# A change to a kernel

A Trainium2 kernel in raw Bass. Each change is traced through the code before it is run; then its result is given, and at the end why.

## The inputs

From the reference program:

~~~python
D_MODEL = 1024
BATCH = 1
SEQ = 512
DEPTH = 1
HEAD_DIM = 64
N_ATTN_HEADS = 8
N_HGRN_HEADS = 8
ATTN_WIDTH = N_ATTN_HEADS * HEAD_DIM
HGRN_WIDTH = N_HGRN_HEADS * HEAD_DIM
MIX_WIDTH = ATTN_WIDTH + HGRN_WIDTH
IN_PROJ_WIDTH = 3 * ATTN_WIDTH + 4 * HGRN_WIDTH
DILATED_CONFIGS = ((128, 1), (512, 4), (2048, 16))
ATTN_BLOCK = 128
HGRN_CHUNK = 32
N_GROUPS = 4
EXPERTS_PER_GROUP = 8
N_EXPERTS = N_GROUPS * EXPERTS_PER_GROUP
EXPERT_TOP_K = 2
D_EXPERT = 512
MOE_BLOCK = 128
EPS = 1e-6
DEPTH_2 = 2
GRID_W = 64
CTX_LEN = 256
N_EVEN = (DEPTH_2 + 1) // 2
N_ODD = DEPTH_2 // 2
D_FF = 4 * D_MODEL
N_MOD = 6
F32 = jnp.float32
MLA_HEADS = 8
MLA_NOPE = 64
MLA_ROPE = 32
MLA_V = 64
MLA_QK = MLA_NOPE + MLA_ROPE
MLA_Q_RANK = 3 * D_MODEL // 8
MLA_KV_RANK = D_MODEL // 4
ROPE_THETA = 10000.0
Q_BLOCK = 128
GLA_HEADS = 4
GLA_DK = 64
GLA_DV = 128
GLA_GATE_RANK = 16
GLA_GATE_NORM = 16.0
GLA_CHUNK = 64
GDN_HEADS = 8
GDN_DK = 64
GDN_DV = 128
GDN_CONV = 3
GDN_CHUNK = 64
def setup_inputs(seed=0):
    out = dict(first_inputs(seed))
    for name, value in second_inputs(seed + 1).items():
        if name != "x":
            out[name + "_2"] = value
    return out
def setup_inputs(seed=0):
    import zlib
    import numpy as np
    out = dict(_drawn_inputs(seed))
    spreads = {}
    factors = {'b_group': 4.838,
     'b_router': 4.939,
     'norm1_w_2': 2.678,
     'mla_q_norm_2': 8.0,
     'mla_w_uq_2': 3.189,
     'mla_kv_norm_2': 8.0,
     'gla_gate_bias_2': 8.0,
     'gla_o_norm_2': 7.632,
     'gdn_o_norm_2': 27.261,
     'norm2_w_2': 5.972}
    for name, (base, spread) in spreads.items():
        noise = np.random.default_rng([zlib.crc32(name.encode()), seed]).standard_normal(out[name].shape)
        drawn = base * np.exp(spread * noise) if base else spread * noise
        out[name] = jnp.asarray(drawn.astype(out[name].dtype))
    for name, factor in factors.items():
        out[name] = (out[name] * factor).astype(out[name].dtype)
    return out
~~~

## The kernel

This version passes the check below. Parts that the changes do not touch are left out, as marked.

~~~python
from contextlib import ExitStack
import numpy as np
import concourse.bass as bass
from concourse import mybir
class Parts:
    pass
P = 128
D = 1024
KT = D // P
S = 512
CTX = 256
TT = S + CTX
# ... lines 13 to 15 left out
FP = mybir.dt.float32
# ... lines 17 to 50 left out
    mult = ((dist >= 0) & (dist <= 128)) * 1.0 + ((dist >= 0) & (dist % 4 == 0)) + ((dist >= 0) & (dist % 16 == 0))
# ... lines 52 to 84 left out
def setup(nc, ctx, d):
    E = Parts()
    E.nc, E.d = nc, d
    E.ps = ctx.enter_context(nc.psum_tensor("ps", [P, 8 * BANK], FP))
    E.bank = lambda b, w=BANK, p=P: E.ps[0:p, b * BANK:b * BANK + w]
    E.hT = ctx.enter_context(nc.sbuf_tensor("hT", [P, KT, TT], FP))
    E.aT = ctx.enter_context(nc.sbuf_tensor("aT", [P, KT, TT], FP))
    E.vcol = ctx.enter_context(nc.sbuf_tensor("vcol", [P, 256], FP))
    E.base = ctx.enter_context(nc.sbuf_tensor("base", [P, 3 * P + 32], FP))
    E.ident, E.ones, E.blk64 = (E.base[:, i * P:(i + 1) * P] for i in range(3))
    E.fold = E.base[:, 3 * P:3 * P + 32]
    E.mod = ctx.enter_context(nc.sbuf_tensor("mod", [P, 2, 6 * KT, 2], FP))
    E.nw = ctx.enter_context(nc.sbuf_tensor("norm_weights", [P, 2, 2, KT, 2], FP))
    E.v = lambda name, i: E.vcol[:, VEC_AT[name] + i:VEC_AT[name] + i + 1]
    def sem(name):
        return nc.alloc_semaphore(name=name)
# ... lines 101 to 115 stand in the diff
            def _(sp):
                sp.dma_start(E.base[:], d["cst"][:, 0:3 * P + 32]).then_inc(base_in, 16)
                for t in range(4):
# ... lines 119 to 126 stand in the diff
                for u in range(8):
                    t, half = u // 2, u % 2
                    if half == 0:
                        pe.wait_ge(x_in[t], 16)
                    if u >= 6:
                        pe.wait_ge(x_dve if half else x_act, 1)
                    for i in range(4):
                        k = 4 * half + i
                        last = pe.transpose(E.bank(u % 6)[:, i * P:(i + 1) * P], xr[:, t, k * P:(k + 1) * P], E.ident)
                    last.then_inc(x_turned, 1)
                pe.wait_ge(vec_in, 32)
                for i in range(2):
                    last = pe.transpose(E.bank(7)[:, i * P:i * P + rows[i]], vrow[0:rows[i], i, :], E.ident[0:rows[i], 0:rows[i]])
                last.then_inc(vec_turned, 1)
# ... lines 141 to 153 stand in the diff
                for t in range(4):
                    act.wait_ge(x_in[t], 16)
                    act.activation(sq[:, t, :], xr[:, t, :], ACT.Square, accum_out=total[:, t:t + 1]).then_inc(squared, 1)
                    act.wait_ge(x_turned, 2 * t + 1)
                    act.activation(E.hT[:, 0:4, t * P:(t + 1) * P], E.bank(2 * t % 6).rearrange("p (k n) -> p k n", k=4), ACT.Copy).then_inc(x_act, 1)
                act.wait_ge(squared, 4)
# ... lines 160 to 168 stand in the diff
                    dve.wait_ge(x_turned, 2 * t + 2)
                    dve.tensor_copy(E.hT[:, 4:8, t * P:(t + 1) * P], E.bank((2 * t + 1) % 6).rearrange("p (k n) -> p k n", k=4)).then_inc(x_dve, 1)
                dve.wait_ge(base_in, 16)
                dve.wait_ge(rooted, 2)
                for t in range(4):
                    dve.tensor_scalar(diag[:, t, :], E.ident, rstd[:, t:t + 1], None, ALU.mult).then_inc(diagonal, 1)
                dve.wait_ge(vec_turned, 1)
                dve.tensor_copy(E.vcol[:, 0:N_VEC], E.bank(7, N_VEC))
def ring_of(E, c, name, ws, slots=2, at_once=True, room=None, early=0):
# ... lines 178 to 180 left out
    G.slots, G.ring = slots, c.enter_context(E.nc.sbuf_tensor(f"{name}_ring", [P, slots, width], FP)) if room is None else room
# ... lines 182 to 196 left out
class Squares:
    def __init__(self, E, name, T):
        self.E, self.T = E, T
        self.squared, self.added = E.sem(f"{name}_squared"), E.sem(f"{name}_squares_added")
# ... lines 201 to 206 left out
    def square(self, act, n):
        if n >= 2:
            act.wait_ge(self.added, max(1, n - 2))
        act.activation(self.square_of(self.E, n, self.T), self.E.hT[:, n, 0:self.T], ACT.Square).then_inc(self.squared, 1)
# ... lines 211 to 218 left out
class Normed:
    def __init__(self, E, c, name, T, scale, shift):
        sb = lambda n: c.enter_context(E.nc.sbuf_tensor(f"{name}_{n}", [P, KT, T], mybir.dt.float32r))
        self.E, self.T, self.scale, self.shift = E, T, scale, shift
        self.segs = [(0, S)] + ([(S, T)] if T > S else [])
        self.high, self.low = sb("x_high"), sb("x_low")
        self.summed, self.rooted, self.scaled, self.x_high, self.x_low = (E.sem(f"{name}_{x}") for x in (
            "summed", "rooted", "scaled", "x_high", "x_low"))
    def sums(self, pe):
        E = self.E
# ... lines 229 to 232 left out
    def root(self, act):
        E, rstd = self.E, Squares.sum_of(self.E, self.T)
        act.preload_act_table_set("natural_log_exp_and_others")
        act.wait_ge(self.summed, 1)
        act.activation(rstd, E.ps[:, 6 * BANK:6 * BANK + self.T], ACT.Ln, scale=1.0 / D, bias=EPS).then_inc(self.rooted, 1)
        act.wait_ge(self.rooted, 1)
        act.activation(rstd, rstd, ACT.Exp, scale=-0.5).then_inc(self.rooted, 1)
# ... lines 240 to 244 left out
    def lows(self, dve):
        E, rstd, ns = self.E, Squares.sum_of(self.E, self.T), len(self.segs)
        def scale(k):
            for s, (a, b) in enumerate(self.segs):
                dve.scalar_tensor_tensor(out=E.aT[:, k, a:b], in0=E.hT[:, k, a:b], scalar=self.scale(k, s), in1=rstd[:, a:b],
                                         op0=ALU.mult, op1=ALU.mult).then_inc(self.scaled, 1)
        dve.wait_ge(self.rooted, 2)
        scale(0)
        for k in range(KT):
            if k + 1 < KT:
                scale(k + 1)
            for s, (a, b) in enumerate(self.segs):
                dve.wait_ge(self.x_high, ns * k + s + 1)
                last = dve.scalar_tensor_tensor(out=self.low[:, k, a:b], in0=E.aT[:, k, a:b], scalar=self.shift(k, s),
                                                in1=self.high[:, k, a:b].bitcast(FP), op0=ALU.add, op1=ALU.subtract)
            last.then_inc(self.x_low, 1)
class NormedOpening(Normed):
# ... lines 262 to 264 left out
        pass
    def highs(self, act):
# ... lines 267 to 283 stand in the diff
        self.roots, self.weights = roots, c.enter_context(E.nc.sbuf_tensor(f"{name}_weights", [P, KT], FP))
        (self.copied, self.ctx_rooted, self.ctx_scaled, self.ctx_high, self.logged, self.squared_root, self.first_root, self.ratio,
         self.second_log, self.second_root, self.joint, self.weighed, self.whole, self.latent_out) = (E.sem(f"{name}_{x}") for x in (
             "copied", "ctx_rooted", "ctx_scaled", "ctx_high", "logged", "squared_root", "first_root", "ratio", "second_log",
# ... lines 288 to 290 left out
        self.both, self.ctx_root = at(7), E.aT[:, 7, S:TT]
    def sums(self, pe):
        E = self.E
        pe.wait_ge(self.copied, 1)
        for row, bank in ((0, 4), (64, 5)):
            last = pe.matmul(E.bank(bank), E.ones[row:row + 1, :], self.sums_out[row:row + 1, :], start=True, stop=True)
# ... lines 297 to 303 stand in the diff
        act.activation(self.ctx_root, self.ctx_root, ACT.Exp, scale=-0.5).then_inc(self.ctx_rooted, 1)
        act.wait_ge(self.summed, 1)
        act.activation(self.log, E.bank(4), ACT.Ln, scale=1.0 / D, bias=EPS).then_inc(self.logged, 1)
        act.wait_ge(self.logged, 1)
        act.activation(self.inverse, self.log, ACT.Exp, scale=-1.0).then_inc(self.squared_root, 1)
        act.activation(self.roots, self.log, ACT.Exp, scale=-0.5).then_inc(self.first_root, 1)
        act.wait_ge(self.ratio, 1)
        act.activation(self.root2, self.mean, ACT.Ln, scale=1.0 / D, bias=EPS).then_inc(self.second_log, 1)
        act.wait_ge(self.second_log, 1)
        act.activation(self.root2, self.root2, ACT.Exp, scale=-0.5).then_inc(self.second_root, 1)
    def highs(self, act):
# ... lines 315 to 354 stand in the diff
            pool.wait_ge(self.ctx_scaled, k + 1)
            pool.tensor_tensor(self.high[:, k, S:TT], E.aT[:, k, S:TT], self.shift(k, 1).to_broadcast([P, CTX]), ALU.add).then_inc(self.ctx_high, 1)
        pool.wait_ge(self.x_low, KT)
        for k in range(KT):
            pool.tensor_tensor(E.hT[:, k, 0:S], E.hT[:, k, 0:S], self.roots, ALU.mult).then_inc(self.latent_out, 1)
        for k in range(KT):
            pool.wait_ge(self.latent_out, k + 1)
            pool.tensor_tensor(E.hT[:, k, 0:S], E.hT[:, k, 0:S], E.v("norm_f_g", k).to_broadcast([P, S]), ALU.mult).then_inc(self.whole, 1)
def gemm(E, name, jobs, banks=8, split=None, ahead=None, normed=None, squares=None, then_fetch=None, then=None, stream=None):
    nc, sem = E.nc, E.sem
    full = sem(f"{name}_bank_full")
    ends, at = [], 0
# ... lines 367 to 375 left out
    panels, panel_of = [], []
# ... lines 377 to 384 left out
    with ExitStack() as c:
# ... lines 386 to 405 left out
            return [(who, max(n for (w_, n), (j, _) in zip(freed_at, units) if j == job and w_ == who))
                    for who in ("act", "dve") if any(w_ == who and j == job for (w_, _), (j, _) in zip(freed_at, units))]
# ... lines 408 to 413 stand in the diff
                G.fetch(sp)
            if stream:
                stream.fetch(sp, 0)
                stream.fetch(sp, 1)
            for j, job in enumerate(jobs):
                if j < slots:
                    continue
                if stream:
                    for g in stream.fetches(ends[j - slots - 1] if j > slots else 0, ends[j - slots]):
                        stream.fetch(sp, g)
                sp.wait_ge(full, ends[j - slots])
# ... lines 425 to 490 left out
        def part_of_panel(eng, me, p):
            if p >= len(panels):
                return
            j, n0, _, m = panels[p]
            w, high, low = tile(j)[:, :, n0:n0 + m], wh[:, p % parts, :, 0:m], wl[:, p % parts, :, 0:m]
            if me == "act":
                if G.early and p < 2:
                    eng.wait_ge(G.early, 16)
                else:
                    eng.wait_ge(loaded[j % slots], arrived(j))
                if p >= parts:
                    eng.wait_ge(full, panels[p - parts][2])
                eng.activation(high, w, ACT.Copy).then_inc(w_high, 1)
            else:
                eng.wait_ge(w_high, p + 1)
                eng.tensor_tensor(low, w, high.bitcast(FP), ALU.subtract).then_inc(w_low, 1)
        def evacuate(eng, me):
            if normed:
                if twice:
                    if me == "act":
# ... lines 511 to 522 stand in the diff
            elif split:
                part_of_panel(eng, me, 0)
                part_of_x(eng, me)
                part_of_panel(eng, me, 1)
            for u, (j, (_, who, ev, _)) in enumerate(units):
                if stream and me == "act" and u == 1:
                    stream.silu(eng)
                if who == me:
                    eng.wait_ge(full, u + 1)
                    ev(eng, u % banks).then_inc(freed[me], 1)
# ... lines 533 to 560 left out
def feature_unit(E, x, n0, m, t0, t1, who, ev, kt=KT):
# ... lines 562 to 564 left out
def token_unit(E, x, t0, n, who, ev, kt=KT, pick=None):
# ... lines 566 to 577 left out
def norm(E, name, src, dst, kt, width, T, scale, shift=None, segs=None):
    nc, sem = E.nc, E.sem
    segs = segs or [(0, T)]
    parts = [(0, min(T, BANK))] + ([(BANK, T)] if T > BANK else [])
    squared, summed, rooted, scaled = (sem(f"{name}_{x}") for x in ("squared", "summed", "rooted", "scaled"))
    with nc.sbuf_tensor(f"{name}_sq", [P, 2, T], FP) as sq, nc.sbuf_tensor(f"{name}_rstd", [P, T], FP) as rstd, \
# ... lines 584 to 613 left out
def gated_norm(E, name, o, dst, tiles, T, width, summer, scale, gate, gate_T=None):
    nc, sem = E.nc, E.sem
    squared, summed, rooted, scaled = (sem(f"{name}_{x}") for x in ("squared", "summed", "rooted", "scaled"))
    per = -(-T // BANK)
    parts = [(0, min(T, BANK))] + ([(BANK, T)] if T > BANK else [])
    with nc.sbuf_tensor(f"{name}_sq", [P, 2, T], FP) as sq, nc.sbuf_tensor(f"{name}_rstd", [P, tiles, T], FP) as rstd, \
# ... lines 620 to 681 left out
        nc, sem = E.nc, E.sem
        self.E = E
# ... lines 684 to 727 left out
        E, b0 = self.E, VEC_AT["ada_b_2"] + 48 * layer
# ... lines 729 to 738 left out
def attention_and_hgrn(E, room, project):
    nc, d, sem = E.nc, E.d, E.sem
    hT, aT = E.hT, E.aT
    with ExitStack() as c:
        sb = lambda n, s: c.enter_context(nc.sbuf_tensor(n, s, FP))
        qkv = sb("a_qkv", [P, 12, S])
        qT, kT, V = (qkv[:, 4 * i:4 * i + 4] for i in range(3))
        H = Parts()
        H.q, later = sb("h_q", [P, 4, S]), sb("h_rest", [P, 2, KT * S])
# ... lines 748 to 754 stand in the diff
        def group(g, kind, dst, ev):
            units = []
# ... lines 757 to 776 left out
        def forget(n):
            def run(act, ps):
                if n == 0:
                    act.wait_ge(stream.full, FIRST)
# ... lines 781 to 783 left out
        gemm(E, "proj1", [group(0, "f", qT, lambda n: act_copy(qT[:, n, :], scale=-0.125)), group(1, "f", kT, None), by_features(2),
                          followed(group(3, "f", H.q, silu(H.q)), turns(2, V)), by_features(5),
                          followed(group(4, "f", H.f, forget), turns(4, H.i)), group(6, "f", H.gate, silu(H.gate))], banks=7, ahead=ring, normed=normed,
             stream=stream)
        ahead.close()
        stream.rows = sb("ada_rows", [P, 512])
        H.dec, H.attn = sb("hg_dec", [P, 4, S // 32]), sb("dil_o", [P, 4, S])
# ... lines 791 to 797 stand in the diff
    def ev(n, s, a, b):
        def run(dve, ps):
            if gate is None:
                return dve.tensor_tensor(E.hT[:, n, a:b], E.hT[:, n, a:b], ps, ALU.add)
            return dve.scalar_tensor_tensor(out=E.hT[:, n, a:b], in0=ps, scalar=gate(n, s), in1=E.hT[:, n, a:b],
                                            op0=ALU.mult, op1=ALU.add)
        return run
    gemm(E, name, [dict(w=kn(w[:, g * 512:(g + 1) * 512]),
# ... lines 806 to 821 stand in the diff
        sc, pT = sb("dil_sc", [P, 3, 2, 512]), sb("dil_pT", [P, 2, 2, 512])
        neg, tot, inv = sb("dil_neg", [P, n, 2]), sb("dil_tot", [P, n, 2]), sb("dil_inv", [P, n, 2])
        lb, omlb = sb("hg_lb", [P, 4]), sb("hg_omlb", [P, 4])
        L_of = lambda t: (units[t][1] + 1) * P
        group_of = lambda u: FIRST + 2 * (u // 4) + u % 4
        last_of_batch = [u for u in range(n) if units[u][1] < 2 and group_of(u) == stream.BATCH - 1][0]
        with nc.Block() as block:
# ... lines 829 to 839 left out
            def _(pool):
# ... lines 841 to 844 left out
                def low(j):
                    pool.tensor_tensor(H.key[:, j, :], H.key[:, j, :], omlb[:, j:j + 1].to_broadcast([P, S]), ALU.mult).then_inc(key_low, 1)
                def end_keys(j):
                    pool.wait_ge(key_low, j + 1)
                    pool.wait_ge(key_end, j + 1)
                    pool.tensor_tensor(H.k_end[:, j, :], H.k_end[:, j, :], H.key[:, j, :], ALU.mult).then_inc(products, 1)
                def in_keys(j):
                    pool.wait_ge(key_in, j + 1)
                    pool.tensor_tensor(H.k_in_tile(j), H.k_in_tile(j), H.key[:, j, :].rearrange("p (a t) -> p a t", a=2), ALU.mult).then_inc(products, 1)
                def queries(j):
                    pool.wait_ge(b_exp, j + 1)
                    pool.tensor_tensor(H.q[:, j, :], H.q[:, j, :], H.f[:, j, :], ALU.mult).then_inc(products, 1)
                pool.wait_ge(bounds, 4)
                for t in range(n + 2):
# ... lines 859 to 866 left out
                        in_keys(j - 1)
                    if r == 1 and j:
# ... lines 869 to 875 stand in the diff
                            pe.wait_ge(biased, 2 * (t - 1))
                        for h2 in range(2):
                            lo = 64 * h2
                            last = pe.matmul(E.bank(2 * (t % 2) + h2, L_of(t)), qT[lo:lo + 64, j, i * P:(i + 1) * P],
                                             kT[lo:lo + 64, j, 0:L_of(t)], start=True, stop=True)
# ... lines 881 to 894 left out
                    if t >= 3:
# ... lines 896 to 901 left out
                        for k in range(i + 1):
                            for h2 in range(2):
                                h = 2 * j + h2
                                last = pe.matmul(E.ps[64 * h2:64 * h2 + 64, 6 * BANK + i * P:6 * BANK + (i + 1) * P], V[:, k, h * 64:(h + 1) * 64],
                                                 pT[:, u % 2, h2, k * P:(k + 1) * P], start=(k == 0), stop=(k == i), skip_group_check=True)
                        last.then_inc(summed, 1)
                    if t - 2 == last_of_batch:
                        stream.fold(pe, 0)
            @block.scalar
            def _(act):
                act.preload_act_table_set("natural_log_exp_and_others")
# ... lines 913 to 918 stand in the diff
                        if u >= 2:
                            act.wait_ge(summed, u - 1)
# ... lines 921 to 926 left out
                    if t >= 3 and units[t - 3][1] == 3:
                        j = units[t - 3][0]
                        act.wait_ge(summed, t - 2)
                        act.activation(H.attn[:, j, :], E.bank(6), ACT.Copy).then_inc(taken, 1)
                    if t < n:
                        j = t // 4
                        if t % 4 == 0:
                            act.wait_ge(gated, j + 1)
                            act.activation(H.f[:, j, :], H.f[:, j, :], ACT.Ln).then_inc(logged, 1)
                        if t % 4 == 2:
                            act.wait_ge(rest, j + 1)
                            act.activation(H.k_end[:, j, :], H.k_end[:, j, :], ACT.Exp).then_inc(key_end, 1)
                            act.activation(H.dec[:, j, :], H.dec[:, j, :], ACT.Exp).then_inc(dec_exp, 1)
                            act.activation(H.k_in_tile(j), H.f[:, j, :].rearrange("p (a t) -> p a t", a=2), ACT.Exp, scale=-1.0).then_inc(key_in, 1)
                            act.wait_ge(key_in, j + 1)
                            act.activation(H.f[:, j, :], H.f[:, j, :], ACT.Exp).then_inc(b_exp, 1)
# ... lines 943 to 992 left out
def hgrn(E, qkv, H, stream, project):
    nc, d, sem = E.nc, E.d, E.sem
    C, NC = 32, S // 32
    aT = E.aT
# ... lines 997 to 1000 left out
    with ExitStack() as c:
        sb = lambda nm, s: c.enter_context(nc.sbuf_tensor(nm, s, FP))
        mask, dS, decx, AT = sb("hg_mask", [P, P]), sb("hg_dS", [P, 64, NC]), sb("hg_decx", [P, 64, NC]), sb("hg_AT", [P, 2, 2, S])
        sq, rstd, asq, arstd = sb("hg_sq", [P, 2, S]), sb("hg_rstd", [P, 2, S]), sb("dil_sq", [P, 4, S]), sb("dil_rstd", [P, S])
# ... lines 1005 to 1188 left out
                def scale(j):
                    dve.wait_ge(rooted, 2 * j + 2)
                    dve.scalar_tensor_tensor(out=aT[:, 4 + j, 0:S], in0=oT[:, j, :], scalar=E.v("hgrn_norm_g", j), in1=rstd[:, j % 2, :],
                                             op0=ALU.mult, op1=ALU.mult).then_inc(scaled, 1)
# ... lines 1193 to 1229 left out
    nc, d, sem = E.nc, E.d, E.sem
    with ExitStack() as c:
        sb = lambda n, s, dt=FP: c.enter_context(nc.sbuf_tensor(n, s, dt))
# ... lines 1233 to 1240 left out
        summed, rooted, scaled, logits, biased, by_token, v, a, ranked, turned, copied, high = (sem(f"route_{x}") for x in (
            "summed", "rooted", "scaled", "logits", "biased", "by_token", "dve", "act", "ranked", "turned", "copied", "high"))
# ... lines 1243 to 1386 left out
def experts(E, R):
    nc, d, sem = E.nc, E.d, E.sem
    FT = D_EXP // P
    FR = mybir.dt.float32r
    with ExitStack() as c:
        sb = lambda n, s, dt=FP: c.enter_context(nc.sbuf_tensor(n, s, dt))
# ... lines 1393 to 1406 left out
        with nc.Block() as block:
# ... lines 1408 to 1543 left out
            def _(dve):
# ... lines 1545 to 1569 left out
                def turn_(q, par, follow):
                    for n in range(KT):
                        dve.wait_ge(scattered, 8 * q + n + 1)
                        dve.tensor_tensor(E.hT[:, n, 0:S], E.hT[:, n, 0:S], E.bank(4 + n % 4), ALU.add).then_inc(added, 1)
# ... lines 1574 to 1600 left out
        last_in, last_out, squared, square_in = (sem(f"exp_last_{n}") for n in ("scattered", "added", "squared", "square_in"))
        lsq = sg[:].rearrange("p (a n) -> p a n", a=1), hid[:].rearrange("p (a n) -> p a n", a=1)
        bank_of = lambda n: (n + 6) % 8
        with nc.Block() as block:
            @block.tensor
            def _(pe):
# ... lines 1607 to 1609 left out
                for n in range(KT):
                    pe.wait_ge(squared, n + 1)
                    pe.matmul(E.bank(6), sum_w[:, n, :], lsq[n % 2][:, 0, :], start=(n == 0), stop=(n == KT - 1)).then_inc(square_in, 1)
                    if n == 1:
# ... lines 1614 to 1619 stand in the diff
                        act.wait_ge(square_in, n - 1)
                    act.activation(lsq[n % 2][:, 0, :], E.hT[:, n, 0:S], ACT.Square).then_inc(squared, 1)
            @block.vector
            def _(dve):
                for n in range(KT):
                    dve.wait_ge(last_in, n + 1)
                    dve.tensor_tensor(E.hT[:, n, 0:S], E.hT[:, n, 0:S], E.bank(bank_of(n)), ALU.add).then_inc(last_out, 1)
# ... lines 1627 to 1633 left out
    nc, d, sem = E.nc, E.d, E.sem
    with ExitStack() as c:
        sb = lambda n, s, dt=FP: c.enter_context(nc.sbuf_tensor(n, s, dt))
        R = Parts()
        R.wr, R.bias, R.iota, R.before, R.slot = sb("r_w", [P, KT, 36]), sb("r_bias", [36, 1]), sb("r_iota", [P, 8]), sb("r_before", [P, P]), \
# ... lines 1639 to 1654 left out
        room = c.enter_context(E.nc.sbuf_tensor("ring", [P, 2, KT * 512], FP))
# ... lines 1656 to 1659 left out
MW = 256
# ... lines 1661 to 1670 left out
        sb = lambda n: c.enter_context(E.nc.sbuf_tensor(f"{name}_{n}", [P, 2, KT, MW], FR))
        self.high, self.low = sb("w_high"), sb("w_low")
        self.ring, self.loaded = ring.ring[:].rearrange("p s (k n) -> p s k n", k=KT), ring.loaded
# ... lines 1674 to 1688 left out
        ring = ring_of(E, c, "mlp0", [mlp_weight(E, 0, g) for g in range(2)], at_once=False)
# ... lines 1690 to 1703 left out
def output_and_mlp(E, c, layer, T, w, ring, ahead, fetch, follow=None):
    with ExitStack() as c1:
        W = WeightParts(E, c1, f"mlp{layer}", ring)
        with ExitStack() as c2:
            if len(ahead.places) < 2:
                ahead.places.append(c2.enter_context(E.nc.sbuf_tensor(f"wout{layer + 2}_room", [P, 2, KT * MW], FP)))
# ... lines 1710 to 1713 left out
        ring.base = 16 * CHUNKS * D_FF // CHUNKS // MW
# ... lines 1715 to 1727 left out
        ring = ring_of(E, c1, "mlp1", [mlp_weight(E, 1, g) for g in range(2)], at_once=False)
        output_and_mlp(E, c1, 1, S, w, ring, project, ring.fetch)
def mlp(E, layer, T, W, end, ring, next_weights):
    nc, d, sem = E.nc, E.d, E.sem
# ... lines 1732 to 1735 left out
    HT, ST, NT = CW // P, CW // MW, MW // P
# ... lines 1737 to 1740 left out
    with ExitStack() as c:
        sb = lambda n, s, dt=FP: c.enter_context(nc.sbuf_tensor(f"{name}_{n}", s, dt))
        wh, wl, w_high, w_low = W.high, W.low, W.w_high, W.w_low
        normed = Normed(E, c, name, T, lambda k, s: E.nw[:, layer, 1, k, s:s + 1], lambda k, s: E.mod[:, layer, 24 + k, s:s + 1])
        xh, xl, x_low = normed.high, normed.low, normed.x_low
        hh, hl = sb("h_high", [P, HT, T], FR), sb("h_low", [P, HT, T], FR)
        r, sq = sb("relu", [P, NT, T]), sb("square", [P, NT, T])
        (full, relus, squares, h_high, h_low, added) = (sem(f"{name}_{x}") for x in (
            "full", "relu", "squared", "h_high", "h_low", "added"))
        bank = lambda st, n, s, w: E.bank(4 * (st % 2) + 2 * n + s, w)
# ... lines 1751 to 1857 left out
def even_mixer(E, ring, project):
    nc, d, sem = E.nc, E.d, E.sem
    w = d["even_w_in_2"][0]
    aT = E.aT
    segs = [(0, S), (S, TT)]
    with ExitStack() as c:
        sb = lambda n, s: c.enter_context(nc.sbuf_tensor(n, s, FP))
# ... lines 1865 to 1881 left out
        ahead = c.enter_context(ExitStack())
        ring = ring_of(E, ahead, "proj2", ws, at_once=False, early=2 * P)
        ring.pending = True
        normed = NormedTwice(E, ahead, "even", lambda k, s: E.nw[:, 0, 0, k, s:s + 1], lambda k, s: E.mod[:, 0, k, s:s + 1], kpe[:, 0:S])
# ... lines 1886 to 1907 left out
        ], ahead=ring, normed=normed, then_fetch=fetch)
        ahead.close()
        qh, V, X.ukv = sb("mla_q", [P, HEADS, TT]), sb("mla_v", [P, 6, 512]), sb("mla_ukv", [P, 2, HEADS * P])
# ... lines 1911 to 1914 left out
def mla_units(E, qh, kh, V, project):
    nc, sem = E.nc, E.sem
    units = [(j, i, h2, 0 if i < 4 else S) for j in range(4) for i in range(6) for h2 in range(2)]
    n = len(units)
    scored, maxed, exped, inverted, divided, turned, evac_a, evac_v, summed, latent_out, ctx_out = (sem(f"mla_{x}") for x in (
        "scored", "maxed", "exped", "inverted", "divided", "turned", "evac_act", "evac_dve", "summed", "latent_out", "ctx_out"))
    with ExitStack() as c:
        sb = lambda nm, s: c.enter_context(nc.sbuf_tensor(nm, s, FP))
# ... lines 1923 to 2033 left out
def gla_and_queries(E, X, cq, ckv, gq, gk, gv, gg, glow, qh, V, gate_dram):
    nc, d, sem = E.nc, E.d, E.sem
# ... lines 2036 to 2041 left out
    sq, rstd = lambda n: E.aT[:, n, :], lambda n: E.aT[:, 5 + n, :]
    wide = lambda b: E.ps[:, b * BANK:b * BANK + TT]
    with ExitStack() as c:
        sb = lambda n, s: c.enter_context(nc.sbuf_tensor(n, s, FP))
# ... lines 2046 to 2300 left out
                def scale(x, first, count, r, gain):
                    dve.wait_ge(rooted, 2 * r + 2)
                    for k in range(count):
                        dve.scalar_tensor_tensor(out=x[:, k, :], in0=x[:, k, :], scalar=E.v(gain, k), in1=rstd(r), op0=ALU.mult,
                                                 op1=ALU.mult).then_inc(scaled, 1)
# ... lines 2306 to 2365 left out
def keys_and_gates(E, X, ckv, kpe, qh, kh, oT, gate_dram):
    nc, d, sem = E.nc, E.d, E.sem
    segs = [(0, S), (S, TT)]
    sq, rstd, dst = (lambda k: E.aT[:, 6 + k % 2, :]), (lambda k: E.aT[:, k, :]), (lambda k: E.aT[:, 4 + k, :])
    wide = lambda k: E.ps[:, 2 * (k % 2) * BANK:2 * (k % 2) * BANK + TT]
    units = [(h, a, b) for h in range(HEADS) for a, b in segs]
    with ExitStack() as c:
        sb = lambda n, s: c.enter_context(nc.sbuf_tensor(n, s, FP))
        cos, sin, rot, part = sb("cos", [P, S]), sb("sin", [P, S]), sb("rot", [P, 32]), sb("rope_part", [P, 2, S])
        gg = sb("gla_gate_back", [P, 4, TT])
        gated, gate_in, loaded, squared, summed, logged, rooted, scaled, unit, unit_out, swapped, partner, owned, done = (sem(f"kag_{n}") for n in (
# ... lines 2377 to 2451 left out
                def scale(k):
                    dve.wait_ge(rooted, k + 1)
                    dve.scalar_tensor_tensor(out=dst(k), in0=oT[:, k, :], scalar=E.v("gla_o_norm_2", 0), in1=rstd(k), op0=ALU.mult,
                                             op1=ALU.mult).then_inc(scaled, 1)
# ... lines 2456 to 2485 left out
def odd_mixer(E, ring, conv_room, project):
    nc, d, sem = E.nc, E.d, E.sem
    w = d["gdn_w_in_2"][0]
    gate_dram = nc.dram_tensor("gdn_gate", [P, KT, S], FP).ap()
    with ExitStack() as c:
        sb = lambda n, s: c.enter_context(nc.sbuf_tensor(n, s, FP))
# ... lines 2492 to 2503 left out
        normed = Normed(E, c2, "odd", TT, lambda k, s: E.nw[:, 1, 0, k, s:s + 1], lambda k, s: E.mod[:, 1, k, s:s + 1])
# ... lines 2505 to 2507 left out
        gemm(E, "proj3", [dict(w=ws[g],
                               units=[feature_unit(E, E.aT, n * P, P, 0, S, "act", silu(gate[:, 2 * g + n, :]))
                                      for n in range(2)]) for g in range(4)] + [
            dict(w=ws[4], units=[feature_unit(E, E.aT, 0, 32, a, b, "dve", dve_copy(ab[:, a:b]))
                                 for a, b in ((0, S), (S, TT))])],
             ahead=ring, normed=normed, then_fetch=lambda sp: gates.fetch(sp, conv, normed))
        G.kt = own[:, 0:NCH * 256].rearrange("p (c j a n) -> p c j a n", c=NCH, j=2, a=2)
        G.S = own[:, NCH * 256:NCH * 256 + 2048].rearrange("p (i n) -> p i n", i=2)
# ... lines 2516 to 2525 left out
        self.E, self.U, self.eye, self.loaded = E, U, eye, E.sem("delta_cst")
        self.lev = E.hT[:, 0:LEVELS, S:S + P]
    def fetch(self, sp):
        E = self.E
# ... lines 2530 to 2536 left out
        self.E, self.G, self.gate, self.ab, self.gate_dram = E, G, gate, ab, gate_dram
# ... lines 2538 to 2540 left out
        self.loaded, self.stored, self.spread, self.cum, self.a, self.v = (E.sem(f"gates_{n}") for n in ("loaded", "stored", "spread", "cum", "act", "dve"))
        self.raw = E.bank(6, 16 * NCH).rearrange("p (s z i n) -> p s z i n", s=NCH, z=2, i=2)
        self.prm_bank = E.bank(6)[:, 16 * NCH:16 * NCH + 16]
        bank = lambda at, n: E.bank(7)[:, at:at + n]
# ... lines 2545 to 2547 left out
        E, d = self.E, self.E.d
# ... lines 2549 to 2573 left out
        E, G = self.E, self.G
# ... lines 2575 to 2634 left out
def short_conv(E, w, q, k, vc, xh, xl, ring, own, gates, constants):
    nc, d, sem = E.nc, E.d, E.sem
# ... lines 2637 to 2639 left out
    sq, rstd = ([own[:, at + TT * i:at + TT * i + TT] for i in range(2)] for at in (3072, 3072 + 2 * TT))
    squared, summed, rooted, used, turned, keys_out = (sem(f"l2_{x}") for x in ("squared", "summed", "rooted", "used", "turned", "keys_out"))
    loaded, ring = ring.loaded, ring.ring[:].rearrange("p s (k n) -> p s k n", k=KT)
    with ExitStack() as c:
        sb = lambda n, s: c.enter_context(nc.sbuf_tensor(n, s, FP))
# ... lines 2645 to 2808 left out
def delta(E, G, O, room, more, gate_dram, project, constants):
    nc, d, sem = E.nc, E.d, E.sem
    with ExitStack() as c:
        sb = lambda n, s: c.enter_context(nc.sbuf_tensor(n, s, FP))
# ... lines 2813 to 2840 left out
        both = lambda t: t.rearrange("p (b n) -> p b n", b=2)
# ... lines 2842 to 2846 left out
        uu, ws, vna, vnv, ds, st, sg, oo, oadd, gate_in, os_, squared, rooted, normed_p, normed_v, turned = (sem(f"delta_{n}") for n in (
# ... lines 2848 to 2852 left out
        def after(eng, s_, u, i=1, per=1):
            if u >= 0:
                eng.wait_ge(s_[u % 2], per * (u // 2) + i)
        def after_lat(eng, s_, u, per=1):
# ... lines 2857 to 3152 left out
                    dve.tensor_tensor(blocks(b["E"]).rearrange("p (z i) n -> p z i n", z=2), region(u, 1).rearrange("p z (i n) -> p z i n", n=64),
                                      G.GC[:, u, :].rearrange("p (z i) -> p z i", z=2).unsqueeze(3).to_broadcast([P, 2, 4, 64]),
                                      ALU.subtract).then_inc(t1[u % 2], 1)
# ... lines 3156 to 3396 left out
~~~

## The check

Each version is built for the chip and then run in the instruction-level simulator with its race detector on. The run must end, and the outputs must be finite and agree with the reference within bounds. A version can fail by a data race, a semaphore race, a deadlock, NaN or inf, wrong values, a read of memory that it has not written, or a refusal by the build. The simulator fills memory that was never written with NaN and refuses most reads of bytes that still belong to an earlier tile.

## Change 1, to the kernel above

~~~diff
--- before.py
+++ after.py
@@ -101,15 +101,17 @@
     E.sem = sem
     E.cst = lambda name: d["cst"][:, CST_AT[name][0]:CST_AT[name][0] + CST_AT[name][1]]
     return E
-def opening(E, ring):
+def context_rows(E):
+    return E.hT[:, :, S:TT].rearrange("p k (t n) -> p t k n", t=2)
+def opening(E, ring, ctx_in):
     nc, d, sem = E.nc, E.d, E.sem
     rows = (P, N_VEC - P)
-    base_in, vec_in, ctx_in, x_in = sem("base_loaded"), sem("vec_loaded"), sem("ctx_loaded"), [sem(f"x_loaded{t}") for t in range(4)]
-    vec_turned, x_turned, x_act, x_dve, ctx_turned, squared, rooted, diagonal = (sem(f"open_{x}") for x in (
-        "vec_turned", "x_turned", "x_act", "x_dve", "ctx_turned", "squared", "rooted", "diagonal"))
+    base_in, vec_in, x_in = sem("base_loaded"), sem("vec_loaded"), [sem(f"x_loaded{t}") for t in range(4)]
+    vec_turned, x_turned, x_act, x_dve, squared, rooted, diagonal = (sem(f"open_{x}") for x in (
+        "vec_turned", "x_turned", "x_act", "x_dve", "squared", "rooted", "diagonal"))
     with ExitStack() as c:
         sb = lambda n, s: c.enter_context(nc.sbuf_tensor(n, s, FP))
-        vrow, xr, cr, sq = sb("vec_rows", [P, 2, P]), sb("x_rows", [P, 4, D]), sb("ctx_rows", [P, 2, D]), sb("x_squares", [P, 4, D])
+        vrow, xr, sq = sb("vec_rows", [P, 2, P]), sb("x_rows", [P, 4, D]), sb("x_squares", [P, 4, D])
         total, rstd, diag = sb("x_total", [P, 4]), sb("x_rstd", [P, 4]), sb("x_diag", [P, 4, P])
         with nc.Block() as block:
             @block.sync
@@ -119,8 +121,9 @@
                     sp.dma_start(xr[:, t, :], d["x"][0][t * P:(t + 1) * P, :]).then_inc(x_in[t], 16)
                 for i in range(2):
                     sp.dma_start(vrow[0:rows[i], i, :], d["vec"][i * P:i * P + rows[i], :]).then_inc(vec_in, 16)
-                sp.dma_start(cr[:], d["ctx_2"][0].rearrange("(t p) n -> p t n", p=P)).then_inc(ctx_in, 16)
                 ring.fetch(sp)
+                for t in range(2):
+                    sp.dma_start(context_rows(E)[:, t], d["ctx_2"][0][t * P:(t + 1) * P, :].rearrange("p (k n) -> p k n", n=P)).then_inc(ctx_in, 16)
             @block.tensor
             def _(pe):
                 pe.wait_ge(base_in, 16)
@@ -141,13 +144,6 @@
                 for t in range(4):
                     pe.wait_ge(diagonal, t + 1)
                     pe.matmul(E.bank(6)[:, t * P:(t + 1) * P], E.ones, diag[:, t, :], start=True, stop=True)
-                pe.wait_ge(ctx_in, 16)
-                for u in range(4):
-                    pe.wait_ge(x_dve if u % 2 else x_act, u // 2 + 2)
-                    for i in range(4):
-                        k = 2 * u + i // 2
-                        last = pe.transpose(E.bank(2 + u)[:, i * P:(i + 1) * P], cr[:, i % 2, k * P:(k + 1) * P], E.ident)
-                    last.then_inc(ctx_turned, 1)
             @block.scalar
             def _(act):
                 act.preload_act_table_set("natural_log_exp_and_others")
@@ -160,9 +156,6 @@
                 act.activation(rstd[:], total[:], ACT.Ln, scale=1.0 / D, bias=EPS).then_inc(rooted, 1)
                 act.wait_ge(rooted, 1)
                 act.activation(rstd[:], rstd[:], ACT.Exp, scale=-0.5).then_inc(rooted, 1)
-                for u in range(4):
-                    act.wait_ge(ctx_turned, u + 1)
-                    act.activation(E.hT[:, 2 * u:2 * u + 2, S:TT], E.bank(2 + u).rearrange("p (k n) -> p k n", k=2), ACT.Copy)
             @block.vector
             def _(dve):
                 for t in range(4):
@@ -267,17 +260,19 @@
         for k in range(KT):
             act.wait_ge(self.scaled, k + 1)
             act.activation(self.high[:, k, :], self.E.aT[:, k, 0:S], ACT.Copy).then_inc(self.x_high, 1)
-    def lows(self, dve):
+    def lows(self, dve, panels):
         E = self.E
         def scale(k):
             dve.scalar_tensor_tensor(out=E.aT[:, k, 0:S], in0=E.hT[:, k, 0:S], scalar=self.scale(k, 0), in1=E.bank(6),
                                      op0=ALU.mult, op1=ALU.mult).then_inc(self.scaled, 1)
         scale(0)
+        panels()
         for k in range(KT):
-            if k + 1 < KT:
-                scale(k + 1)
             dve.wait_ge(self.x_high, k + 1)
             dve.tensor_tensor(self.low[:, k, :], E.aT[:, k, 0:S], self.high[:, k, :].bitcast(FP), ALU.subtract).then_inc(self.x_low, 1)
+            for ahead in ((1, 2) if k == 0 else (k + 2,)):
+                if ahead < KT:
+                    scale(ahead)
 class NormedTwice(Normed):
     def __init__(self, E, c, name, scale, shift, roots):
         Normed.__init__(self, E, c, name, TT, scale, shift)
@@ -297,7 +292,6 @@
         last.then_inc(self.summed, 1)
     def root(self, act):
         E = self.E
-        act.preload_act_table_set("natural_log_exp_and_others")
         act.activation(self.sums_out, E.bank(6), ACT.Copy).then_inc(self.copied, 1)
         act.activation(self.ctx_root, E.bank(7, CTX), ACT.Ln, scale=1.0 / D, bias=EPS).then_inc(self.ctx_rooted, 1)
         act.wait_ge(self.ctx_rooted, 1)
@@ -315,40 +309,45 @@
         for k in range(KT):
             act.wait_ge(self.scaled, k + 1)
             act.activation(self.high[:, k, 0:S], self.E.aT[:, k, 0:S], ACT.Identity, bias=self.shift(k, 0)).then_inc(self.x_high, 1)
+    def context(self, dve, k):
+        E = self.E
+        dve.scalar_tensor_tensor(out=E.aT[:, k, S:TT], in0=E.hT[:, k, S:TT], scalar=self.scale(k, 1), in1=self.ctx_root,
+                                 op0=ALU.mult, op1=ALU.mult).then_inc(self.ctx_scaled, 1)
     def before_weights(self, dve):
         E = self.E
         g = VEC_AT["norm_f_g"]
         dve.tensor_tensor(self.weights[:], E.vcol[:, g:g + KT], E.nw[:, 0, 0, :, 0], ALU.mult).then_inc(self.weighed, 1)
-        def context(k):
-            dve.scalar_tensor_tensor(out=E.aT[:, k, S:TT], in0=E.hT[:, k, S:TT], scalar=self.scale(k, 1), in1=self.ctx_root,
-                                     op0=ALU.mult, op1=ALU.mult).then_inc(self.ctx_scaled, 1)
         dve.wait_ge(self.ctx_rooted, 2)
         for k in range(3):
-            context(k)
+            self.context(dve, k)
         dve.wait_ge(self.squared_root, 1)
         dve.tensor_tensor(self.mean, E.bank(5), self.inverse, ALU.mult).then_inc(self.ratio, 1)
-        for k in range(3, KT):
-            context(k)
+        for k in range(3, 5):
+            self.context(dve, k)
         dve.wait_ge(self.second_root, 1)
         dve.wait_ge(self.first_root, 1)
         dve.tensor_tensor(self.both, self.root2, self.roots, ALU.mult).then_inc(self.joint, 1)
         dve.wait_ge(self.joint, 1)
         dve.wait_ge(self.weighed, 1)
-    def lows(self, dve):
+    def lows(self, dve, panels):
         E = self.E
         def scale(k):
             dve.scalar_tensor_tensor(out=E.aT[:, k, 0:S], in0=E.hT[:, k, 0:S], scalar=self.weights[:, k:k + 1], in1=self.both,
                                      op0=ALU.mult, op1=ALU.mult).then_inc(self.scaled, 1)
         scale(0)
+        panels()
         for k in range(KT):
-            if k + 1 < KT:
-                scale(k + 1)
+            if 1 <= k < 4:
+                self.context(dve, k + 4)
             dve.wait_ge(self.ctx_high, k + 1)
             dve.wait_ge(self.x_high, k + 1)
             for s, (a, b) in enumerate(self.segs):
                 last = dve.scalar_tensor_tensor(out=self.low[:, k, a:b], in0=E.aT[:, k, a:b], scalar=self.shift(k, s),
                                                 in1=self.high[:, k, a:b].bitcast(FP), op0=ALU.add, op1=ALU.subtract)
             last.then_inc(self.x_low, 1)
+            for ahead in ((1, 2) if k == 0 else (k + 2,)):
+                if ahead < KT:
+                    scale(ahead)
     def beside(self, pool):
         E = self.E
         for k in range(KT):
@@ -408,6 +407,7 @@
         if panels:
             G.split_done = w_low
         twice = isinstance(normed, NormedTwice)
+        between = twice or isinstance(normed, NormedOpening)
         @block.sync
         def _(sp):
             if G.pending:
@@ -511,12 +511,15 @@
                         normed.root(eng)
                     else:
                         normed.before_weights(eng)
-                part_of_panel(eng, me, 0)
-                part_of_panel(eng, me, 1)
+                if me == "act" or not between:
+                    part_of_panel(eng, me, 0)
+                    part_of_panel(eng, me, 1)
                 if me == "act":
                     if not twice:
                         normed.root(eng)
                     normed.highs(eng)
+                elif between:
+                    normed.lows(eng, lambda: [part_of_panel(eng, me, p) for p in range(2)])
                 else:
                     normed.lows(eng)
                 part_of_panel(eng, me, 2)
@@ -748,7 +751,8 @@
         H.f, H.i, H.gate, H.key = (later[:, i // 2, 4 * S * (i % 2):4 * S * (i % 2 + 1)].rearrange("p (n t) -> p n t", n=4) for i in range(4))
         w = d["w_in"][0]
         ring = ring_of(E, c, "proj1", [kn(w[:, g * S:(g + 1) * S]) for g in range(7)], at_once=False, room=room, early=2 * P)
-        opening(E, ring)
+        ctx_in = sem("ctx_loaded")
+        opening(E, ring, ctx_in)
         stream = Modulation(E, c, later, room)
         ahead = c.enter_context(ExitStack())
         normed = NormedOpening(E, ahead, "n1", S, lambda k, s: E.v("norm1_g", k), None)
@@ -791,7 +795,7 @@
         H.k_in = lambda j, t: aT[:, 2 * j + t // 2, S + P * (t % 2):S + P * (t % 2) + P]
         H.k_in_tile = lambda j: aT[:, 2 * j:2 * j + 2, S:TT]
         H.k_end = aT[:, 4:8, 0:S]
-        dilated(E, qT, kT, V, H, stream)
+        dilated(E, qT, kT, V, H, stream, ctx_in)
         hgrn(E, qkv, H, stream, project)
 def resid_gemm(E, name, w, x, T, gate, squares=None, then_fetch=None, then=None, ahead=None):
     segs = [(0, S)] + ([(S, T)] if T > S else [])
@@ -806,16 +810,17 @@
                         units=[feature_unit(E, x, n * P, P, a, b, "dve", ev(4 * g + n, s, a, b))
                                for n in range(4) for s, (a, b) in enumerate(segs)]) for g in range(2)],
          split=(x, KT, T), squares=squares, then_fetch=then_fetch, then=then, ahead=ahead)
-def dilated(E, qT, kT, V, H, stream):
+def dilated(E, qT, kT, V, H, stream, ctx_in):
     nc, d, sem = E.nc, E.d, E.sem
     C, NC = 32, S // 32
     units = [(j, i) for j in range(4) for i in range(4)]
     n = len(units)
     bias_in, reset_in = [sem(f"dil_bias{j}") for j in range(4)], sem("dil_reset")
     (scored, biased, exped, inverted, divided, turned, turn_act, turn_dve, summed, taken, bounds, bound_exp, gated, logged, cum,
-     ends, rest, key_in, b_exp, key_end, dec_exp, key_low, products) = (sem(f"dil_{x}") for x in (
+     ends, rest, key_in, b_exp, key_end, dec_exp, key_low, products, ctx_turned, ctx_out) = (sem(f"dil_{x}") for x in (
          "scored", "biased", "exped", "inverted", "divided", "turned", "turn_act", "turn_dve", "summed", "taken", "bounds", "bound_exp",
-         "gated", "logged", "cum", "ends", "rest", "key_in", "b_exp", "key_end", "dec_exp", "key_low", "products"))
+         "gated", "logged", "cum", "ends", "rest", "key_in", "b_exp", "key_end", "dec_exp", "key_low", "products", "ctx_turned",
+         "ctx_out"))
     with ExitStack() as c:
         sb = lambda nm, s: c.enter_context(nc.sbuf_tensor(nm, s, FP))
         bias, reset = sb("dil_bias", [P, HEADS, 512]), sb("hg_reset", [P, S])
@@ -869,7 +874,22 @@
                         queries(j - 1)
             @block.tensor
             def _(pe):
+                def context(u):
+                    for i in range(4):
+                        k = 2 * u + i // 2
+                        last = pe.transpose(E.bank((6, 4, 5, 6)[u])[:, i * P:(i + 1) * P], context_rows(E)[:, i % 2, k], E.ident)
+                    last.then_inc(ctx_turned, 1)
                 for t in range(n + 3):
+                    if t == 1:
+                        pe.wait_ge(ctx_in, 32)
+                        for u in range(3):
+                            context(u)
+                    if t == 2:
+                        pe.wait_ge(ctx_out, 1)
+                        context(3)
+                        pe.wait_ge(ctx_out, 3)
+                    if t == 3:
+                        pe.wait_ge(ctx_out, 4)
                     if t < n:
                         j, i = units[t]
                         if t >= 2:
@@ -913,6 +933,9 @@
                 act.wait_ge(bounds, 1)
                 act.activation(lb[:], lb[:], ACT.Exp).then_inc(bound_exp, 1)
                 for t in range(n + 3):
+                    for u in ((0, 1), (2, 3))[t - 1] if t in (1, 2) else ():
+                        act.wait_ge(ctx_turned, u + 1)
+                        act.activation(E.hT[:, 2 * u:2 * u + 2, S:TT], E.bank((6, 4, 5, 6)[u]).rearrange("p (k n) -> p k n", k=2), ACT.Copy).then_inc(ctx_out, 1)
                     if 2 <= t <= n + 1:
                         u = t - 2
                         act.wait_ge(turned, u + 1)
@@ -1614,6 +1637,7 @@
                         pe.matmul(E.bank(7, CTX), E.ones, ctx_sum, start=True, stop=True)
             @block.scalar
             def _(act):
+                act.preload_act_table_set("natural_log_exp_and_others")
                 for n in range(KT):
                     act.wait_ge(last_out, n + 1)
                     if n >= 2:
~~~

### Trace

1. Hunks in order.
- `opening`: `cr`, the context transposes and their ACT copies go. Two DMAs put raw context rows in `hT[:, :, S:TT]` on `ctx_in`.
- `NormedOpening.lows`: takes `panels`; scale order changes.
- `NormedTwice`: one table preload goes, `context` becomes a method, contexts 5 to 7 move into `lows`.
- `gemm`: DVE's panels 0 and 1 run inside `lows` when `between`.
- `attention_and_hgrn`: allocates `ctx_in` and passes it on.
- `dilated`: semaphores `ctx_turned`, `ctx_out`; PE transposes to banks 6, 4, 5, 6; ACT copies into `hT`.
- `experts`: a table preload is added.

2. Shapes. `context_rows(E)` views `[P, 8, 256]` as `[P, 2, 8, 128]`; `[:, t]` is `[P, 8, 128]`. The source `[128, 1024]` becomes `[128, 8, 128]`. The steps stay inside a partition and dim 0 is the partition. Each 128-element run is 512 bytes. Legal on the SP queue.

3. Does the DMA collide with the opening? ACT writes `hT[:, 0:4, t*P:(t+1)*P]` and DVE the same columns of `4:8`, all below 512. The DMA writes columns 512 to 767. The printed proj1 reads (`scale`) use `hT[:, k, 0:S]`. The bytes are disjoint, though the DMA may outlive the opening block. Users in unprinted `Modulation` lines cannot be checked.

4. Removed waits: PE's `ctx_in` 16, the `x_dve`/`x_act` waits and ACT's `ctx_turned` waits. They guarded only the load of `cr` and banks 2 to 5, for the removed transposes and copies. Earlier waits `x_dve if half else x_act, 1` for u = 6, 7 remain. Diagonal matmuls use bank 6 after `diagonal`, which is untouched.

5. Semaphore count. Two DMAs add 16 each, and PE waits for 32, the full total. The Trainium skill's DMA page warns that partial values of a shared semaphore prove nothing; here only the final total is used, so both have landed.

6. Transposes, t = 1. For u = 0: i = 0..3 gives k = 0, 0, 1, 1 and halves 0, 1, 0, 1, in columns 0, 128, 256, 384 of bank 6. Reading that as `p (k n)` with k=2 gives feature tile k with rows 0 to 255 in order, what `hT[:, 0:2, S:TT]` needs. For u = 3, k = 6, 7, bank 6 again.

7. In-place overwrite. ACT's copy u writes tiles 2u and 2u+1. Only transposes of the same u read them, and `last.then_inc(ctx_turned, 1)` precedes `act.wait_ge(ctx_turned, u + 1)`. The PE page gives matmuls completion in program order, so the last one covers all four. The copy is also ordered behind the DMA through PE's wait.

8. Banks. Scores use `2 * (t % 2) + h2`, banks 0 to 3. Context goes to 6, 4, 5 at t = 1. At t = 2, `ctx_out` 1 proves bank 6 was read, then context 3 refills it. The wait for 3 proves 4 and 5 were read before this trip's remaining work; ACT's `turned` wait begins at t = 2, which matches the first probability transpose there. At t = 3 the wait for 4 frees bank 6 before the first value matmul under `if t >= 3`. Could ACT read a bank PE is writing? Copy 0 on bank 6 overlaps transposes into 4 and 5; copies 1 and 2 overlap bank 6. They are different banks, so no collision. The exact banks of the probability transposes are left out.

9. Is there a cycle? PE at t = 1 waits only for DMA before its contexts. ACT at t = 1 needs `ctx_turned` 1 and 2, both from that trip. PE at t = 2 needs `ctx_out` 1 from ACT's t = 1, then emits `ctx_turned` 4, then waits for 3. ACT's t = 2 opens with copy 2 (needs 3, already issued) and copy 3 (needs 4, before PE's wait for 3). ACT's t = 0 work waits on `gated`, whose increment is left out. PE at t = 3 needs 4, given at ACT's start of t = 2. No cycle in the printed lines. In middle trip t = 8 and last t = 18 nothing new is emitted.

10. Opening `lows`. DVE issues scale 0, panels 0 and 1, low 0, scales 1 and 2, low 1, scale 3, ..., low 5, scale 7, low 6, low 7. ACT issues panel highs 0 and 1 before `highs`, so DVE's waits `w_high` 1 and 2 need nothing later from DVE. Low k needs `x_high` k+1, hence `scaled` k+1: scale k precedes low k for every k. That same wait covers DVE's read of its own `aT` result. Bank 6 is also gemm's seventh bank (`banks=7`); `scaled` 8, which precedes `x_high` 8, still precedes the last low, and scale 7 stands before low 6 as in the old sequence.

11. `NormedTwice`. Contexts 0 to 4 run before; 5, 6, 7 come at k = 1, 2, 3. Low k waits `ctx_high` k+1, and Pool needs `ctx_scaled` k+1. Low 5 waits for 6, and context 5 came at k = 1; low 7 waits for 8, supplied at k = 3. Is `ctx_root` overwritten early? It is `aT[:, 7, S:TT]`, overwritten only by context 7, the last of its readers, element on element. `both` comes from `at(7)`, whose definition is left out; if it is tile 7, scale 7 is last there too.

12. Scratch life. Could scales 1 and 2 destroy `log`, `mean` or `root2`? `before_weights` waits `second_root` and `first_root`, and `joint` proves `root2` was consumed before scale 0. Contexts only touch columns from S. ACT's root needs `ratio`, issued after context 2, before any panel wait on DVE, so no cycle.

13. Removed preload. The ScalarE page warns that a function missing from the active set gives garbage, but says the back end loads a set before each activation needing it. The experts' Square follows the same set name that opening uses with Square and Copy. No numeric effect follows from the printed lines.

14. Names and space. `between` is defined before use; base `Normed` still gets `lows(eng)`. `cr` gave back 8 KiB per partition and no tensor was added. One semaphore is added net; the total cannot be formed, as allocation lines are left out.

15. Weighing. No fault was found. The riskiest access is the in-place context copy over DMA-written rows, closed by `act.wait_ge(ctx_turned, u + 1)` behind `pe.wait_ge(ctx_in, 32)`; next is bank 6, closed by `pe.wait_ge(ctx_out, 4)`. Remaining risk lies in unprinted readers of the context columns before t = 2 ends. The forecast is a pass.

Verdict before the run: it passes the check (chance of passing: 83 in 100).

### Result

The version passed the check. It also gave the right result on a Trainium2 chip.

## Why change 1 passed

A near version failed with a data race:

~~~text
PsumBankConflict: PSUM bank conflict (core 0): PE WRITE(ps) and the earlier Activation READ(ps) both use PSUM bank 4, partitions 0-31, and nothing orders them: the earlier instruction is Activation instruction #88 and engine PE is only synchronized with Activation instructions through #87.
Prior Instruction I-1852 : ACT Activation wait:S[dil_ctx_turned]>=4 out=[dt.float32@hT_set+5120:[[6144, 128], [768, 2], [1, 256]]] in=[dt.float32@ps_set+2048:[[4096, 128], [1, 512]], 0, 1, 0] func=ActivationFunctionType.Copy  update:S[dil_ctx_out]++1
[cut]
~~~

From that version to this one:

~~~diff
--- before.py
+++ after.py
@@ -878,5 +878,5 @@
                     for i in range(4):
                         k = 2 * u + i // 2
-                        last = pe.transpose(E.bank(4 + u % 3)[:, i * P:(i + 1) * P], context_rows(E)[:, i % 2, k], E.ident)
+                        last = pe.transpose(E.bank((6, 4, 5, 6)[u])[:, i * P:(i + 1) * P], context_rows(E)[:, i % 2, k], E.ident)
                     last.then_inc(ctx_turned, 1)
                 for t in range(n + 3):
@@ -936,5 +936,5 @@
                     for u in ((0, 1), (2, 3))[t - 1] if t in (1, 2) else ():
                         act.wait_ge(ctx_turned, u + 1)
-                        act.activation(E.hT[:, 2 * u:2 * u + 2, S:TT], E.bank(4 + u % 3).rearrange("p (k n) -> p k n", k=2), ACT.Copy).then_inc(ctx_out, 1)
+                        act.activation(E.hT[:, 2 * u:2 * u + 2, S:TT], E.bank((6, 4, 5, 6)[u]).rearrange("p (k n) -> p k n", k=2), ACT.Copy).then_inc(ctx_out, 1)
                     if 2 <= t <= n + 1:
                         u = t - 2
~~~

The easiest place to break is the fourth context tile. At t = 2 the tensor engine issues `context(3)`, then waits only for `ctx_out` 3, which covers copies 0, 1 and 2. Copy 3 may still be reading its bank while the tensor engine goes on with the rest of the trip.

In this version `E.bank((6, 4, 5, 6)[u])` puts that tile in bank 6. The printed lines next write bank 6 in the value matmuls, guarded by `if t >= 3`, and `pe.wait_ge(ctx_out, 4)` stands before them. Banks 4 and 5 belong to copies 1 and 2, which the wait for 3 covers.

The near version used `E.bank(4 + u % 3)`, so u = 3 fell on bank 4. The message names the activation that waits for `dil_ctx_turned` >= 4, reading at ps+2048, which is 4 * 512, bank 4. The tensor engine was synchronized only through #87, likely copy 2. Its write is not named; it is likely a probability transpose of t = 2, whose lines are left out.

The deciding rule is stated by the message and by the Trainium skill's PSUM page: two engines must not use one bank and quadrant at once without an order between them. This version also gave the right result on the chip; the near version on a chip is not run.

The trace in hindsight. The forecast was right. Step 8 decided it: the wait for `ctx_out` 3 frees banks 4 and 5, and the wait for 4 frees bank 6 before the first value matmul. Step 8 inferred from ACT's `turned` wait that probability transposes begin at t = 2, and said that their exact banks are left out; the near version's conflict on bank 4 fits this. Steps 3 and 15 left open unprinted users of the context columns, and step 11 the place of `at(7)`. The pass shows that the checker found no fault there.

To carry over. When borrowed PSUM banks are released by a count on a semaphore, list which bank each count frees and compare it with the next writer of that bank. The last copy, not yet covered by the first wait, must sit in a bank that is reused only after a wait that covers that copy, such as the final wait here.
